# A change to a kernel

A Trainium2 kernel in Tile. Each change is traced through the code before it is run; then its result is given, and at the end why.

## The inputs

From the reference program:

~~~python
D_MODEL = 1024
BATCH = 1
SEQ = 1024
DEPTH = 2
GRID_W = 64
CTX_LEN = 256
N_MIXERS = 3
N_HEADS = 16
N_KV_HEADS = 4
HEAD_DIM = D_MODEL // N_HEADS
Q_PER_KV = N_HEADS // N_KV_HEADS
QKV_DIM = (N_HEADS + 2 * N_KV_HEADS) * HEAD_DIM
ATTN_SCALE = HEAD_DIM ** -0.5
ROPE_THETA = 10000.0
BLOCK_Q = 128
WINDOW = 128
NA_WIN_H = 8
NA_WIN_W = 16
N_GROUPS = 4
EXPERTS_PER_GROUP = 8
N_EXPERTS = N_GROUPS * EXPERTS_PER_GROUP
TOP_K_IN_GROUP = 2
EXPERT_HIDDEN = D_MODEL // 2
MOE_BLOCK = 128
NORM_EPS = 1e-6
NEG_INF = -1e30
N_A_LAYERS = (DEPTH + N_MIXERS - 1) // N_MIXERS
N_B_LAYERS = (DEPTH + N_MIXERS - 2) // N_MIXERS
N_C_LAYERS = DEPTH // N_MIXERS
kernel_name = 'hybrid_dit_window_dense_natten_hmoe'
_drawn_inputs = setup_inputs
def setup_inputs(seed: int = 0) -> dict:
    key = jax.random.key(seed)
    ks = jax.random.split(key, 24)
    def nrm(k, shape, s):
        return jax.random.normal(k, shape, jnp.float32) * s
    d, f, hd = D_MODEL, EXPERT_HIDDEN, N_HEADS * HEAD_DIM
    return {
        'x': nrm(ks[0], (BATCH, SEQ, d), 1.0),
        'c': nrm(ks[1], (BATCH, d), 1.0),
        'ctx': nrm(ks[2], (BATCH, CTX_LEN, d), 1.0),
        'c_ctx': nrm(ks[3], (d,), 1.0),
        'w_ada': nrm(ks[4], (DEPTH, d, 6 * d), 0.5 * d ** -0.5),
        'b_ada': nrm(ks[5], (DEPTH, 6 * d), 0.02),
        'g_attn': 1.0 + nrm(ks[6], (DEPTH, d), 0.05),
        'w_qkv': nrm(ks[7], (DEPTH, d, QKV_DIM), d ** -0.5),
        'w_o': nrm(ks[8], (DEPTH, hd, d), hd ** -0.5),
        'sink_a': nrm(ks[9], (N_A_LAYERS, N_HEADS), 1.0),
        'gq_b': 1.0 + nrm(ks[10], (N_B_LAYERS, HEAD_DIM), 0.05),
        'gk_b': 1.0 + nrm(ks[11], (N_B_LAYERS, HEAD_DIM), 0.05),
        'rpb_c': nrm(ks[12], (N_C_LAYERS, N_HEADS, 2 * NA_WIN_H - 1, 2 * NA_WIN_W - 1), 0.5),
        'g_ffn': 1.0 + nrm(ks[13], (DEPTH, d), 0.05),
        'w_group': nrm(ks[14], (DEPTH, d, N_GROUPS), d ** -0.5),
        'b_group': nrm(ks[15], (DEPTH, N_GROUPS), 0.01),
        'w_router': nrm(ks[16], (DEPTH, d, N_EXPERTS), d ** -0.5),
        'b_router': nrm(ks[17], (DEPTH, N_EXPERTS), 0.01),
        'w_gate': nrm(ks[18], (DEPTH, N_EXPERTS, d, f), d ** -0.5),
        'w_up': nrm(ks[19], (DEPTH, N_EXPERTS, d, f), d ** -0.5),
        'w_down': nrm(ks[20], (DEPTH, N_EXPERTS, f, d), f ** -0.5),
        'g_final': 1.0 + nrm(ks[21], (d,), 0.05),
    }
def setup_inputs(seed=0):
    import zlib
    import numpy as np
    out = dict(_drawn_inputs(seed))
    spreads = {}
    factors = {'g_attn': 6.578,
     'sink_a': 8.0,
     'gq_b': 8.0,
     'gk_b': 8.0,
     'b_group': 8.0,
     'b_router': 6.091}
    for name, (base, spread) in spreads.items():
        noise = np.random.default_rng([zlib.crc32(name.encode()), seed]).standard_normal(out[name].shape)
        drawn = base * np.exp(spread * noise) if base else spread * noise
        out[name] = __import__('jax').numpy.asarray(drawn.astype(out[name].dtype))
    for name, factor in factors.items():
        out[name] = (out[name] * factor).astype(out[name].dtype)
    return out
~~~

## The kernel

This version passes the check below. Parts that the changes do not touch are left out, as marked.

~~~python
from contextlib import ExitStack
import numpy as np
import concourse.bass as bass
import concourse.tile as tile
from concourse import mybir
from concourse.bass import ds
from concourse.masks import make_identity
F32 = mybir.dt.float32
F32R = mybir.dt.float32r
BF16 = mybir.dt.bfloat16
I32 = mybir.dt.int32
U32 = mybir.dt.uint32
# ... lines 13 to 17 left out
P = 128
D = 1024
KD = D // P
SEQ = 1024
CTX = 256
NLAT = SEQ // P
NCTX = CTX // P
NT = NLAT + NCTX
H = 16
KV = 4
HD = 64
# ... lines 29 to 34 left out
def rope_tables():
# ... lines 36 to 38 left out
    quarter = HD // 4
# ... lines 40 to 46 left out
def run(steps):
    while True:
        try:
            next(steps)
        except StopIteration as end:
            return end.value
def together(*many):
    many = list(many)
    while many:
        for g in list(many):
            try:
                next(g)
# ... lines 59 to 63 left out
    def tile(self, shape, dt, name, **kw):
        return self.tiles[name] if name in self.tiles else self.pool.tile(shape, dt, name=name, **kw)
class Kernel:
# ... lines 67 to 73 left out
    def pool(self, ctx, name, bufs=1, **kw):
        return ctx.enter_context(self.tc.tile_pool(name=name, bufs=bufs, reuse_waits="tile", **kw))
    def run(self):
        with ExitStack() as ctx:
            self.cp = self.pool(ctx, "consts")
            self.dram = self.pool(ctx, "scratch", space=DRAM)
            self.consts()
            self.mod = [self.scratch(f"mod{i}", [2, 6 * D], F32) for i in range(2)]
            self.x1 = [self.scratch(f"x1_{i}", [NT * P, D], F32) for i in range(2)]
            self.x2 = self.scratch("x2", [SEQ, D], F32)
            self.hf = [self.scratch(f"hf{i}", [NT * P, D], F32) for i in range(2)]
            self.y = [self.scratch(f"y{i}", [2 * NT * P, D], F32) for i in range(2)]
            self.lst = [self.scratch(f"lst{i}", [NT * P * NE, 4], I32) for i in range(2)]
            self.hT = [[self.scratch(f"hT{i}_{t}", [P, 2 * KD * P], F32) for t in range(NT)] for i in range(2)]
            self.qT = [[self.scratch(f"qT{i}_{t}", [P, 2, H * P], F32) for t in range(NT)] for i in range(2)]
            self.oT = [[self.scratch(f"oT{i}_{t}", [P, KD * P], F32) for t in range(NT)] for i in range(2)]
            for i in range(2):
                self.layer(i)
            self.final()
    def consts(self):
# ... lines 94 to 96 left out
        self.identR = cp.tile([P, P], F32R, name="identR")
        nc.vector.tensor_copy(self.identR, self.identF)
# ... lines 99 to 124 left out
        self.cos = cp.tile([P, NLAT, HD], F32, name="cos")
        nc.scalar.dma_start(self.cos, A["rope_cos"].rearrange("(t p) d -> p t d", p=P))
        self.sin = cp.tile([P, NLAT, HD], F32, name="sin")
# ... lines 128 to 146 left out
        self.sink = cp.tile([P, H], F32, name="sink")
        nc.scalar.dma_start(self.sink, bass.AP(tensor=sk.tensor, offset=sk.offset, ap=[[0, P], [1, H]]))
        self.sink3 = cp.tile([65, H], BF16, name="sink3")
        nc.vector.memset(self.sink3, 0.0)
        part = cp.tile([65, H], BF16, name="sinkp")
        for r in range(3):
            nc.vector.tensor_copy(part, self.sink[:65])
            nc.vector.tensor_copy(self.sink3[32 * r:32 * r + 1], part[32 * r:32 * r + 1])
            nc.vector.tensor_tensor(self.sink[:65], self.sink[:65], part, op=OP.subtract)
# ... lines 156 to 164 left out
    def ada_start(self):
        nc, tc, A = self.nc, self.tc, self.A
        with tc.tile_pool(name="c2p", bufs=1) as sb, tc.tile_pool(name="c2q", bufs=1, space=PSUM) as ps:
# ... lines 168 to 175 left out
    def ada_block(self, i, B, wp, sb, ps):
        nc, A = self.nc, self.A
        w_ada, b_ada = A["w_ada"], A["b_ada"]
        st = {}
        def step(k):
            if k == 0:
                st["pm"] = ps.tile([P, 512], F32, name="pm", bufs=1)
                st["b"] = sb.tile([P, 512], F32, name="bA", bufs=1)
                for g in range(4):
                    nc.sync.dma_start(st["b"][32 * g:32 * g + 2],
# ... lines 186 to 189 left out
            for g in range(4):
                nc.tensor.matmul(st["pm"][32 * g:32 * g + 2, :], lhsT=self.cT[:, k:2 * KD:KD],
                                 rhs=w[:, g * 512:(g + 1) * 512], start=(k == 0), stop=(k == KD - 1),
                                 tile_position=(0, 32 * g))
            if k == KD - 1:
                m = sb.tile([P, 512], F32, name="mA", bufs=1)
                for g in range(4):
                    r = slice(32 * g, 32 * g + 2)
                    nc.vector.tensor_tensor(m[r], st["pm"][r], st["b"][r], op=OP.add)
                    nc.sync.dma_start(self.mod[i][:, B * 2048 + g * 512:B * 2048 + (g + 1) * 512], m[r])
        return [lambda k=k: step(k) for k in range(KD)]
    def split(self, hi, lo, src):
        self.nc.scalar.activation(hi, src, AF.Copy)
        self.nc.vector.tensor_tensor(lo, src, hi.bitcast(F32), op=OP.subtract)
# ... lines 204 to 230 left out
    def head_rms(self, pool, q, nh, gb):
        nc = self.nc
        q3 = q.rearrange("p (h d) -> p h d", d=HD)
        sq = pool.tile([P, nh * HD], F32, name="sq", bufs=1)
        nc.scalar.activation(sq, q, AF.Square)
        yield
        ss = pool.tile([P, nh], F32, name="ssh")
        nc.vector.tensor_reduce(ss, sq.rearrange("p (h d) -> p h d", d=HD), axis=AX.X, op=OP.add)
        yield
        r = self.rstd(pool, ss, HD, nh, "rstdh")
        yield
        nc.vector.tensor_tensor(q3, q3, r[:, :, None].to_broadcast([P, nh, HD]), op=OP.mult)
        yield
        nc.gpsimd.tensor_tensor(q3, q3, gb[:, None, :].to_broadcast([P, nh, HD]), op=OP.mult)
    def rope(self, pool, q, t, nh, name):
        nc = self.nc
        r = pool.tile([P, nh * HD], F32, name=name)
        s = pool.tile([P, nh * HD], F32, name="sq", bufs=1)
        v = lambda a: a.rearrange("p (h d) -> p h d", d=HD)
        cb = self.cos[:, t, None, :].to_broadcast([P, nh, HD])
        nc.gpsimd.tensor_tensor(v(r), v(q), cb, op=OP.mult)
        w = lambda a, j: a.rearrange("p (h c j d) -> p h c j d", c=2, j=2, d=16)[:, :, :, j, :]
        for j in range(2):
            sb = self.sin[:, t, :].rearrange("p (c j d) -> p c j d", c=2, j=2)[:, None, :, j, :]
            nc.vector.tensor_tensor(w(s, j), w(q, 1 - j), sb.to_broadcast([P, nh, 2, 16]), op=OP.mult)
        yield
        nc.vector.tensor_tensor(r, r, s, op=OP.add)
        return r
    def layer(self, i):
        with ExitStack() as c3, ExitStack() as c4:
          with ExitStack() as ctx:
            kvp = self.pool(ctx, f"kv{i}")
            self.KT = kvp.tile([P, 2, KV, NT * P], F32R, name="KT")
            self.V = kvp.tile([P, NT, KV * HD], F32, name="V")
# ... lines 265 to 271 left out
            with ExitStack() as c2:
                self.wq = [None, None]
                half = lambda b: self.pool(c2, f"wq{i}_{b}").tile([P, 2, KD // 2, H * HD], F32R, name="wq")
# ... lines 275 to 290 left out
    def worow(self, i, c):
        src = self.A["w_o"][i].rearrange("(q s j d) n -> q s d j n", q=2, s=2, j=4, d=HD)
# ... lines 293 to 316 left out
    def combine(self, i, t, pool, gt):
# ... lines 318 to 322 left out
        yield
        nc.scalar.activation(y[:, 0, :], y[:, 0, :], AF.Copy, scale=self.wts[i][:, t, 0:1])
        yield
        nc.vector.scalar_tensor_tensor(y[:, 1, :], y[:, 1, :], self.wts[i][:, t, 1:2], y[:, 0, :],
                                       op0=OP.mult, op1=OP.add)
        yield
        nc.gpsimd.tensor_tensor(y[:, 1, :], y[:, 1, :], gt, op=OP.mult)
        yield
        nc.vector.tensor_tensor(x, x, y[:, 1, :], op=OP.add)
        return x
    def keys(self, i):
        nc, tc, A = self.nc, self.tc, self.A
        with ExitStack() as ctx:
            wp = self.pool(ctx, f"kw{i}", side="right")
            st = self.pool(ctx, f"kst{i}", 2, side="right")
# ... lines 338 to 341 left out
            if i:
                gk = self.bcast(wp, A["gk_b"][0], HD, "gk")
                gt = [self.bcast(wp, self.mod[0][v, 5 * D:6 * D], D, f"gt{v}") for v in range(2)]
            def load(t):
                v = int(t >= NLAT)
                if i == 0:
                    x = sb.tile([P, D], F32, name="x")
                    src = A["ctx"][0, (t - NLAT) * P:(t - NLAT + 1) * P, :] if v else A["x"][0, t * P:(t + 1) * P, :]
                    nc.sync.dma_start(x, src)
                else:
                    x = yield from self.combine(0, t, sb, gt[v])
# ... lines 353 to 355 left out
                yield
            def norm(t):
# ... lines 358 to 363 left out
                yield
                r = self.rstd(sb, ss, D, 1, "rstd")
                yield
                nc.vector.tensor_scalar(X[t], x, r, None, op0=OP.mult)
                yield
            def turn(t):
                v = int(t >= NLAT)
                x = X.pop(t)
# ... lines 372 to 376 left out
                yield
# ... lines 378 to 384 left out
                yield
                HL[t] = hl = sb.tile([P, 2, KD, P], F32R, name="hl")
                nc.scalar.activation(hl[:, 0], h, AF.Copy)
                yield
# ... lines 389 to 391 left out
                yield
            def product(t):
                hl = HL.pop(t)
                pk = ps.tile([P, 512], F32, name="pk")
                for k in range(KD):
                    self.mm3(pk, hl, w, k, slice(0, 512), k == 0, k == KD - 1)
                    if k % 2:
                        yield
                PK[t] = pk
            def post(t):
                v = int(t >= NLAT)
                pk = PK.pop(t)
                nc.scalar.activation(self.V[:, t, :], pk[:, KV * HD:], AF.Copy)
                kk = sb.tile([P, KV * HD], F32, name="kk")
                nc.scalar.activation(kk, pk[:, :KV * HD], AF.Copy)
                yield
                if i:
                    yield from self.head_rms(sb, kk, KV, gk)
                    yield
                if not v:
                    kk = yield from self.rope(sb, kk, t, KV, "kr")
                    yield
                k2 = sb.tile([P, 2, KV, 2, HD], F32R, name="k2")
                kb = kk.rearrange("p (h d) -> p h d", d=HD)[:, :, None, :].to_broadcast([P, KV, 2, HD])
                nc.vector.tensor_copy(k2[:, 0], kb)
                c = 1 if i else 2
                nc.vector.tensor_tensor(k2[:, 1, :, :c], kb[:, :, :c], k2[:, 0, :, :c].bitcast(F32), op=OP.subtract)
                if i:
                    nc.vector.tensor_copy(k2[:, 1, :, 1, :8], self.ones8[:, None, :].to_broadcast([P, KV, 8]))
                K2[t] = k2
                yield
            def turn_keys(t):
                k2 = K2.pop(t)
                pT = ps.tile([P, 2, KV, P], F32R, name="pT", bufs=1)
                for a in range(2):
                    m = 72 if a and i else P
                    for g in range(KV):
                        nc.tensor.transpose(pT[:m, a, g, :], k2[:, a, g].rearrange("p c d -> p (c d)")[:, :m], self.identR)
                    yield
                    nc.scalar.activation(self.KT[:m, a, :, t * P:(t + 1) * P], pT[:m, a].bitcast(F32), AF.Copy)
                yield
            if i == 0:
                run(load(0))
                run(load(1))
                run(norm(0))
                run(turn(0))
                w = self.load_split(wp, st, A["w_qkv"][i][:, H * HD:], 2 * KV * HD, "wkv")
                run(norm(1))
                run(turn(1))
                for t in range(NT):
                    if t + 2 < NT:
                        run(load(t + 2))
                    run(product(t))
                    if t + 2 < NT:
                        run(norm(t + 2))
                        run(turn(t + 2))
                    run(post(t))
                    run(turn_keys(t))
                    if 1 <= t <= KD:
                        self.load_wq(i, st, t - 1)
                return
            stages = ((turn, 1), (product, 0), (turn_keys, -2), (post, -1), (norm, 2), (load, 3))
            for t in range(-3, NT + 2):
                if t == -1:
                    w = self.load_split(wp, st, A["w_qkv"][i][:, H * HD:], 2 * KV * HD, "wkv")
                together(*[f(t + d) for f, d in stages if 0 <= t + d < NT])
                if 1 <= t <= 4:
                    self.load_wq(i, st, t - 1)
    def load_wq(self, i, stage, k, name="raw"):
        raw = stage.tile([P, H * HD], F32, name=name)
        self.nc.sync.dma_start(raw, self.A["w_qkv"][i][k * P:(k + 1) * P, :H * HD])
        w = self.wq[k // 4]
        self.split(w[:, 0, k % 4, :], w[:, 1, k % 4, :], raw)
    def queries(self, i):
        nc, tc, A = self.nc, self.tc, self.A
        nq = NT if i == 0 else NLAT
        with ExitStack() as ctx:
            wp = self.pool(ctx, f"qc{i}")
            sb = self.pool(ctx, f"qb{i}", 2)
            ps = self.pool(ctx, f"qp{i}", 2, space=PSUM)
            if i:
# ... lines 473 to 478 stand in the diff
            def load(t):
                HL[t] = sb.tile([P, 2, KD, P], F32R, name="hl")
                nc.sync.dma_start(HL[t].rearrange("p a k n -> p (a k n)").bitcast(F32), self.hT[i][t])
            def product(t):
                hl = HL.pop(t)
                PQ[t] = pq = ps.tile([P, D], F32, name="pq")
                for k in range(KD):
# ... lines 486 to 491 stand in the diff
                return q
# ... lines 493 to 532 stand in the diff
        nc = self.nc
        st = {}
        def norm():
            if i:
# ... lines 537 to 556 stand in the diff
            yield parts(rot)
            for b in range(0, H, nh):
                yield turn(rot, b)
    def attention(self, i):
        nc, tc = self.nc, self.tc
        nq = NT if i == 0 else NLAT
        G = 4 if i == 0 else 2
        width = 1024 if i == 0 else 1536
        with ExitStack() as ctx:
            sb = self.pool(ctx, f"ab{i}", 2)
            ps = self.pool(ctx, f"ap{i}", 2, space=PSUM)
            bg = []
            if i == 0:
                wada = self.pool(ctx, "adaw", 2)
                for a, B in ((0, 1), (0, 2), (1, 0), (1, 1), (1, 2)):
                    bg += self.ada_block(a, B, wada, sb, ps)
            order = [0, nq - 1] + list(range(1, nq - 1))
            units = [(t, 2 * pair + s, g0, j) for t in order for pair in range(2) for g0 in range(0, 4, G)
                     for s in range(2) for j in range(G)]
            QT, OT, PTS, PR, SOFT = {}, {}, {}, {}, {}
            def keytiles(t):
                if t >= NLAT:
                    return []
                return list(range(max(0, t - 1), min(NLAT, t + 2))) if i == 0 else list(range(NLAT))
            place = lambda rot: sb.tile([P, H, P], F32R, name=f"qt{rot}")
            def load(t):
                for rot in range(2 if t < NLAT else 1):
                    QT[t, rot] = place(rot)
                    nc.sync.dma_start(QT[t, rot].rearrange("p h n -> p (h n)").bitcast(F32), self.qT[i][t][:, rot, :])
            def scores(u):
                t, kv, g0, j = u
                h = kv * 4 + g0 + j
                kt = keytiles(t)
                nr = len(kt) * P
                nk = nr + CTX
                off = 512 - nr if i == 0 else 0
                st = {}
                def rot(c):
                    if c == 0:
                        st["S"] = ps.tile([P, width], F32, name="S")
                    S = st["S"]
                    k0 = kt[0] * P + c
                    n = min(512, nr - c)
                    if i == 0:
                        m0 = kt[0] - t + 1
                        nc.tensor.matmul(S[:, off:off + nr], lhsT=self.identB,
                                         rhs=self.mask[:, m0:m0 + len(kt), :].rearrange("p a n -> p (a n)"),
                                         start=True, stop=False)
                    for a in range(2):
                        nc.tensor.matmul(S[:, off + c:off + c + n], lhsT=QT[t, 1][:, h, :],
                                         rhs=self.KT[:, a, kv, k0:k0 + n], start=(a == 0 and i == 1), stop=(a == 1))
                def last():
                    if not nr:
                        st["S"] = ps.tile([P, width], F32, name="S")
                    S = st["S"]
                    for a in range(2):
                        nc.tensor.matmul(S[:, off + nr:off + nk], lhsT=QT[t, 0][:, h, :],
                                         rhs=self.KT[:, a, kv, SEQ:SEQ + CTX], start=(a == 0), stop=(a == 1))
                    if i == 0:
                        nc.tensor.matmul(S[:, off + nk:off + nk + 1], lhsT=self.onesB[:65, :],
                                         rhs=self.sink3[:, h:h + 1], start=True, stop=True)
                    S = S[:, off:off + nk + 1 - i]
                    s4 = sb.tile([P, 2], F32, name="s4", bufs=5)
                    st.update(S=S, nm=s4[:, 0:1], su=s4[:, 1:2])
                def top():
                    nc.vector.tensor_reduce(st["nm"], st["S"], axis=AX.X, op=OP.max, negate=True)
                def expo():
                    st["p"] = sb.tile([P, nk + 1 - i], F32, name="p", bufs=5)
                    nc.scalar.activation(st["p"], st["S"], AF.Exp, bias=st["nm"], accum_out=st["su"])
                def norm():
                    nc.vector.reciprocal(st["su"], st["su"])
                    nc.vector.tensor_scalar(st["p"][:, :nk], st["p"][:, :nk], st["su"], None, op0=OP.mult)
                    PR[u] = st["p"]
                SOFT[u] = (top, expo, norm)
                return [lambda c=c: rot(c) for c in range(0, nr, 512)] + [last]
            def transposes(u):
                t, kv, g0, j = u
                tiles = keytiles(t) + [NLAT, NLAT + 1]
                n = len(tiles)
                cuts = {2: [0, 2], 4: [0, 2, 4], 5: [0, 3, 5], 10: [0, 4, 8, 10]}[n]
# ... lines 637 to 640 left out
                p = PR.pop(u)
                PT = PTS[g, s]
                def part(a):
                    lo, hi = cuts[a], cuts[a + 1]
                    pT = ps.tile([P, 4, P], F32, name="pT", bufs=2 if i == 0 else 1)
                    for c in range(lo, hi):
                        nc.tensor.transpose(pT[:, c - lo, :], p[:, c * P:(c + 1) * P], self.identF)
                    out[a] = pT
                def evict(a):
                    lo, hi = cuts[a], cuts[a + 1]
                    dst = PT[:, lo:hi, j * P:(j + 1) * P]
                    if i and a == 1:
                        nc.vector.tensor_copy(dst, out[a][:, :hi - lo, :])
                    else:
                        nc.scalar.activation(dst, out[a][:, :hi - lo, :], AF.Copy)
# ... lines 656 to 658 left out
                return [(lambda a=a: part(a), lambda a=a: evict(a)) for a in range(len(cuts) - 1)]
            def values(g, tiles):
                t, pair, g0 = g
                st = {}
                def step(j):
                    if j == 0:
                        st["po"] = ps.tile([P, G * P], F32, name="po", bufs=1)
                    po = st["po"]
                    for s in range(2):
                        kv = 2 * pair + s
                        nc.tensor.matmul(po[64 * s:64 * s + 64, :],
                                         lhsT=self.V[:, tiles[j], kv * HD:(kv + 1) * HD],
# ... lines 671 to 677 left out
                    if c + G == KD:
                        nc.sync.dma_start(self.oT[i][t], OT.pop(t).rearrange("p c n -> p (c n)"))
# ... lines 680 to 686 left out
            given = Given(sb, {"q2": two[0].rearrange("p a n -> p (a n)").bitcast(F32R)
                               .rearrange("p (h a d) -> p h a d", h=H, a=2),
                               "sq": two[1][:, 0, :], "qr": two[1][:, 1, :]})
            turning = self.query_steps(i, nq - 1, self.last_q, given, place,
                                       lambda: ps.tile([P, 4, P], F32, name="pT", bufs=2 if i == 0 else 1).bitcast(F32R),
                                       4, lambda rot, qt: QT.update({(nq - 1, rot): qt}))
            SK = 3
            TURN = {3: 1, 4: 1, 6: 2, 7: 2, 8: 1, 11: 2, 12: 2}
            for n in range(len(units) + SK):
                sp = scores(units[n]) if n < len(units) else []
                tp = transposes(units[n - SK]) if n >= SK else []
                for _ in range(TURN.get(n, 0)):
                    run(next(turning, iter(())))
                if n < len(units) and n and n % H == 0 and n // H + 1 < nq:
                    load(order[n // H + 1])
                take = -(-len(pending) // (2 * G - (n - SK) % (2 * G)))
                pv = [pending.pop(0) for _ in range(min(take, len(pending)))]
                if bg and n % 3 == 1:
                    bg.pop(0)()
# ... lines 706 to 708 left out
                for a in range(na):
# ... lines 710 to 715 left out
                    if a == 0 and 2 <= n <= len(units) + 1:
                        SOFT.pop(units[n - 2])[2]()
# ... lines 718 to 731 left out
    def dense(self, i):
        nc, tc = self.nc, self.tc
        with ExitStack() as ctx:
# ... lines 735 to 737 left out
            order = [0, 1, NLAT - 1] + list(range(2, NLAT - 1))
# ... lines 739 to 746 left out
            place = lambda rot: sb.tile([P, H, P], F32R, name=f"qt{rot}")
            def load(t):
                for rot in range(2):
                    QT[t, rot] = place(rot)
                    nc.sync.dma_start(QT[t, rot].rearrange("p h n -> p (h n)").bitcast(F32), self.qT[i][t][:, rot, :])
            def again(n):
                t, pair = pairs[n]
                QS[n] = sb.tile([72, 2, 8, P], F32R, name="qs")
                for rot in range(2):
                    src = QT[t, rot][:64, 8 * pair:8 * pair + 8, :]
                    if n == 0 and rot:
                        nc.scalar.activation(QS[n][:64, rot], src.bitcast(F32), AF.Copy)
                    else:
                        nc.sync.dma_start(QS[n][:64, rot].bitcast(F32), src.bitcast(F32))
            def natural(n, h):
                t, pair = pairs[n]
                kv = 2 * pair + h // 4
                S = ps.tile([P, SEQ + CTX], F32, name="S")
                for c, m, rot in ((0, 512, 1), (512, 512, 1), (SEQ, CTX, 0)):
                    nc.tensor.matmul(S[:, c:c + m], lhsT=QT[t, rot][:, 8 * pair + h, :],
                                     rhs=self.KT[:, 0, kv, c:c + m], start=True, stop=True)
                if h == 0:
                    MX[n] = sb.tile([P, 8], F32, name="mx")
                return lambda: nc.vector.tensor_reduce(MX[n][:, h:h + 1], S, axis=AX.X, op=OP.max, negate=True)
            def scores(n, j):
                t, pair = pairs[n]
                rot = int(j < NLAT)
                b = ps.tile([P, 2, 512], F32, name="T", bufs=2)
                for s in range(2):
                    kv, c = 2 * pair + s, slice(j * P, (j + 1) * P)
                    q = QT[t, rot][:, 8 * pair + 4 * s:8 * pair + 4 * s + 4, :].rearrange("p h q -> p (h q)")
                    nc.tensor.matmul(b[:, s], lhsT=self.KT[:, 0, kv, c], rhs=q, start=True, stop=False)
                    q = QS[n][:, rot, 4 * s:4 * s + 4, :].rearrange("p h q -> p (h q)")
# ... lines 780 to 782 left out
            def values(n, j):
                if j == 0:
                    PO[n] = ps.tile([P, 512], F32, name="po")
                for s in range(2):
                    kv = 2 * pairs[n][1] + s
                    nc.tensor.matmul(PO[n][64 * s:64 * s + 64, :], lhsT=self.V[:, j, kv * HD:(kv + 1) * HD],
# ... lines 789 to 809 left out
            def out(n):
# ... lines 811 to 814 left out
                nc.scalar.activation(OT[t][:, 4 * pair:4 * pair + 4, :], PO.pop(n).rearrange("p (g q) -> p g q", g=4),
                                     AF.Copy)
            def total(n, b):
# ... lines 818 to 820 left out
                if n < len(pairs) - 1:
                    nc.scalar.activation(SUM[n], b[:, :512], AF.Copy)
# ... lines 823 to 826 left out
            def divide(n):
                t, pair = pairs[n]
                o = OT[t][:, 4 * pair:4 * pair + 4, :]
                nc.vector.tensor_tensor(o, o, SUM.pop(n).rearrange("p (g q) -> p g q", g=4), op=OP.mult)
                if pair:
                    nc.sync.dma_start(self.oT[i][t], OT.pop(t).rearrange("p c n -> p (c n)"))
            QT[0, 0], QT[0, 1] = self.first_q
            spare = [self.wop.tile([P, 2, D], F32, name=f"fq{j}") for j in range(2)]
            given = Given(sb, {"q2": spare[0].rearrange("p a n -> p (a n)").bitcast(F32R)
                               .rearrange("p (h a d) -> p h a d", h=H, a=2),
# ... lines 837 to 839 left out
            turning = self.query_steps(i, NLAT - 1, self.last_q, given, place,
                                       lambda: ps.tile([P, 4, P], F32, name="T", bufs=2).bitcast(F32R),
                                       4, lambda rot, qt: QT.update({(NLAT - 1, rot): qt}))
            turning = (None for steps in turning for _ in steps)
# ... lines 844 to 849 left out
            for n in range(N + 1):
                if n >= 4 and n % 2 == 0 and n // 2 + 1 < NLAT:
                    load(order[n // 2 + 1])
                for j in range(NT if n < N else 1):
# ... lines 854 to 858 left out
                    if n + 1 < N:
                        if j < 8:
                            after.append(natural(n + 1, j))
# ... lines 862 to 884 left out
                    if n < 3:
                        next(turning, None)
# ... lines 887 to 892 left out
    def project(self, i):
        nc, tc, A = self.nc, self.tc, self.A
        nt = NT if i == 0 else NLAT
        nv = 2 if i == 0 else 1
        with ExitStack() as ctx:
# ... lines 898 to 901 left out
            def load(t):
                v = int(t >= NLAT)
# ... lines 904 to 908 left out
                else:
                    src = A["ctx"][0, (t - NLAT) * P:(t - NLAT + 1) * P, :] if v else A["x"][0, t * P:(t + 1) * P, :]
# ... lines 911 to 913 left out
            def product(t):
                ol = O.pop(t)
                PO[t] = po = ps.tile([P, D], F32, name="po")
                for k in range(KD):
                    for n in range(2):
                        s = slice(n * 512, (n + 1) * 512)
                        self.mm3(po[:, s], ol, wo, k, s, k == 0, k == KD - 1)
            def post(t):
                v = int(t >= NLAT)
                x = X.pop(t)
                g = sb.tile([P, D], F32, name="g")
                nc.vector.tensor_tensor(g, PO.pop(t), gta[v], op=OP.mult)
                nc.vector.tensor_tensor(x, x, g, op=OP.add)
                nc.sync.dma_start(self.x1[i][t * P:(t + 1) * P, :], x)
                r = self.row_rstd(sb, x)
                hh = sb.tile([P, D], F32, name="hh")
                nc.vector.scalar_tensor_tensor(hh, x, r, gf[v], op0=OP.mult, op1=OP.mult)
                nc.gpsimd.tensor_tensor(hh, hh, shf[v], op=OP.add)
                nc.sync.dma_start(self.hf[i][t * P:(t + 1) * P, :], hh)
                pt = ps.tile([P, KD, P], F32, name="pt", bufs=1)
                for k in range(KD):
                    nc.tensor.transpose(pt[:, k, :], hh[:, k * P:(k + 1) * P], self.identF)
                hT = sb.tile([P, KD, P], F32, name="hT")
                nc.scalar.activation(hT[:, :4], pt[:, :4], AF.Copy)
                nc.vector.tensor_copy(hT[:, 4:], pt[:, 4:])
                pr = ps.tile([P, P], F32, name="pl", bufs=1)
                for k in range(KD):
                    nc.tensor.matmul(pr[:40, :], lhsT=wr[:, k, :], rhs=hT[:, k, :], start=(k == 0), stop=(k == KD - 1))
                lt = sb.tile([40, P], F32, name="lt")
                nc.vector.tensor_copy(lt, pr[:40, :])
                pl = ps.tile([P, 40], F32, name="pl", bufs=1)
                nc.tensor.transpose(pl, lt, self.identF[:40, :40])
                self.route(i, t, sb, ps, pl, br, macc, dl, plist, V, late, t == nt - 1)
# ... lines 947 to 968 left out
            late = wp.tile([P, nt, 2, 32], BF16, name="late")
# ... lines 970 to 973 left out
            for t in range(nt):
                product(t)
# ... lines 976 to 979 left out
                if t:
                    post(t - 1)
            post(nt - 1)
# ... lines 983 to 997 left out
    def route(self, i, t, sb, ps, pl, br, macc, dl, plist, V, late, last):
# ... lines 999 to 1035 left out
        for k in range(2):
# ... lines 1037 to 1039 left out
            nc.vector.tensor_scalar(late[:, t, k], self.slots[:, P:], rk[:, k:k + 1], None, op0=OP.is_equal)
            nc.tensor.matmul(plist[:, 0, :], lhsT=R[:, k], rhs=V[:, t, k].rearrange("p c e -> p (c e)"),
                             start=(t == 0 and k == 0), stop=(last and k == 1))
        if last:
            self.lists(sb, plist, 0, self.list0)
            for b in range(2 * t + 2):
                for g in range(4):
                    nc.tensor.matmul(plist[32 * g:32 * g + 32, 1, :], lhsT=late[:, b // 2, b % 2],
# ... lines 1048 to 1080 left out
    def moe(self, i):
        nc, tc, A = self.nc, self.tc, self.A
        nt = NT if i == 0 else NLAT
        AHEAD = 4
        raw = self.raw
        with ExitStack() as ctx:
# ... lines 1087 to 1145 left out
            def product(out, x, w, cols, first, last):
                nc.tensor.matmul(out, lhsT=x[:, 0], rhs=w[:, 0, cols], start=first, stop=False)
                nc.tensor.matmul(out, lhsT=x[:, 0], rhs=w[:, 1, cols], start=False, stop=False)
                nc.tensor.matmul(out, lhsT=x[:, 1], rhs=w[:, 0, cols], start=False, stop=last)
            def gate_up(e, c, halves=(0, 1)):
                a, r = divmod(c, 4)
                w = hl[e, c].rearrange("p a (k n) -> p a k n", n=HID)
                for b in halves if a else (0,):
# ... lines 1154 to 1156 left out
                    for k in range(2):
                        kk = 2 * r + k
                        product(pg[e, a, b], xT[e][:, :, kk], w[:, :, k], slice(b * n, b * n + n), kk == 0, kk == KD - 1)
# ... lines 1160 to 1164 left out
            def further(e, idx):
# ... lines 1166 to 1188 left out
                nc.scalar.activation(yo, py, AF.Copy)
# ... lines 1190 to 1239 left out
            for e in range(NE):
# ... lines 1241 to 1259 left out
                nc.scalar.activation(hT[:, 0, :2], ph[:, :2], AF.Copy)
# ... lines 1261 to 1265 left out
                nc.scalar.activation(hT[:, 0, 2:], ph[:, 2:], AF.Copy)
# ... lines 1267 to 1269 left out
                py = ps.tile([P, D], F32, name="py")
                for k in range(4):
                    for n in range(2):
                        cols = slice(n * 512, (n + 1) * 512)
                        product(py[:, cols], hT[:, :, k], hl[e, 8 + k], cols, k == 0, k == 3)
# ... lines 1275 to 1277 left out
                nc.scalar.activation(yo, py, AF.Copy)
                scatter(yo, list0[:, 1, e:e + 1])
                ahead()
    def final(self):
        nc, tc, A = self.nc, self.tc, self.A
        with tc.tile_pool(name="fw", bufs=1) as wp, tc.tile_pool(name="fb", bufs=3) as sb:
            gt = self.bcast(wp, self.mod[1][0, 5 * D:6 * D], D, "gt")
            gf = self.bcast(wp, A["g_final"], D, "gf")
            for t in range(NLAT):
                x = run(self.combine(1, t, sb, gt))
# ... lines 1288 to 1292 left out
def kernel(**inputs):
# ... lines 1294 to 1302 left out
    with tile.TileContext(nc) as tc:
        Kernel(tc, aps, out).run()
    r = _run(nc, [arrays], core_ids=[0])
    return r.results[0]["out_0"]
~~~

## The check

Each version is built for the chip and then run in the instruction-level simulator with its race detector on. The run must end, and the outputs must be finite and agree with the reference within bounds. A version can fail by a data race, a semaphore race, a deadlock, NaN or inf, wrong values, a read of memory that it has not written, or a refusal by the build. The simulator fills memory that was never written with NaN and refuses most reads of bytes that still belong to an earlier tile. Tile gives a tile its slot at its first write; tiles of one tag take their slots in the order in which the code first writes them, while other ready work may be reordered; a deadlock over slots is found when the kernel is built.

## Change 1, to the kernel above

~~~diff
--- before.py
+++ after.py
@@ -473,6 +473,7 @@
                 self.gq = self.bcast(self.qp, A["gq_b"][0], HD, "gq")
                 nc.vector.tensor_scalar(self.gq, self.gq, HD ** -0.5, None, op0=OP.mult)
             HL, PQ = {}, {}
+            tops_left = iter(())
             if i:
                 for k in range(4, KD):
                     self.load_wq(i, sb, k, "qr")
@@ -486,6 +487,7 @@
                     for n in range(2):
                         s = slice(n * 512, (n + 1) * 512)
                         self.mm3(pq[:, s], hl, self.wq[k // 4], k, s, k == 0, k == KD - 1, k % 4)
+                    yield
             def copy(t):
                 q = self.qp.tile([P, D], F32, name="q")
                 nc.scalar.activation(q, PQ.pop(t), AF.Copy, scale=1.0 if i else HD ** -0.5)
@@ -493,40 +495,54 @@
             def post(t):
                 def turned(rot, qt):
                     nc.sync.dma_start(self.qT[i][t][:, rot, :], qt.rearrange("p h n -> p (h n)").bitcast(F32))
-                nh = 4 if i else H // 2
                 place = lambda rot: sb.tile([P, H, P], F32R, name="qt")
-                part = lambda: ps.tile([P, nh, P], F32R, name="pT")
-                for steps in self.query_steps(i, t, copy(t), sb, place, part, nh, turned):
-                    run(steps)
+                part = lambda: ps.tile([P, 4, P], F32R, name="pT", bufs=2 if i else 4)
+                steps = list(self.query_steps(i, t, copy(t), sb, place, part, 4, turned))
+                before = (0, 1, 6) if t < NLAT else (0, 1)
+                for k in before:
+                    run(steps[k])
+                return [f for k, f in enumerate(steps) if k not in before]
             def natural(h):
                 for c, m, rot in ((0, 512, 1), (512, 512, 1), (SEQ, CTX, 0)):
                     S = ps.tile([P, 512], F32, name="S")
                     nc.tensor.matmul(S[:, :m], lhsT=self.first_q[rot][:, h, :], rhs=self.KT[:, 0, h // 4, c:c + m],
                                      start=True, stop=True)
                     nc.vector.tensor_reduce(tops[:, h, c // 512:c // 512 + 1], S[:, :m], axis=AX.X, op=OP.max, negate=True)
+                    yield
             if i:
                 tops = wp.tile([P, 8, 3], F32, name="tops")
+                tops_left = (None for h in range(8) for _ in natural(h))
                 self.first_top = self.qp.tile([P, 8], F32, name="top")
             load(0)
             load(1)
+            turns = []
             for t in range(nq):
-                product(t)
+                late = turns
+                if t:
+                    turns = post(t - 1)
+                for k, _ in enumerate(product(t)):
+                    if k >= 6:
+                        late = late + turns[:1]
+                        del turns[:1]
+                    if late:
+                        run(late.pop(0))
+                    if t >= 3 and k in (0,1,2,4,5):
+                        next(tops_left, None)
+                for f in late:
+                    run(f)
                 if t + 2 < nq:
                     load(t + 2)
-                if t:
-                    post(t - 1)
-                if i and t >= 2:
-                    for h in range(8):
-                        if 2 + h * (nq - 2) // 8 == t:
-                            natural(h)
-                if t == (1 if i else nq - 1):
+                if t == (2 if i else nq - 1):
                     self.first_q = []
                     for rot in range(2):
                         qt = self.fqp.tile([P, 2, D], F32, name=f"fq{rot}")
                         qt = qt.rearrange("p a n -> p (a n)").bitcast(F32R)
                         nc.sync.dma_start(qt.bitcast(F32), self.qT[i][0][:, rot, :])
                         self.first_q.append(qt.rearrange("p (h n) -> p h n", h=H))
+            for f in turns:
+                run(f)
             if i:
+                run(tops_left)
                 nc.vector.tensor_reduce(self.first_top, tops, axis=AX.X, op=OP.min)
             self.last_q = copy(nq - 1)
     def query_steps(self, i, t, q, pool, place, part, nh, then):
@@ -537,20 +553,22 @@
                 yield from self.head_rms(pool, q, H, self.gq)
         def parts(rot):
             src = (yield from self.rope(pool, q, t, H, "qr")) if rot else q
-            st["q2"] = pool.tile([P, H, 2, HD], F32R, name="q2", bufs=2)
-            hi, lo = st["q2"][:, :, 0, :], st["q2"][:, :, 1, :]
+            q2 = pool.tile([P, H, 2, HD], F32R, name="q2", bufs=2)
+            hi, lo = q2[:, :, 0, :], q2[:, :, 1, :]
             src = src.rearrange("p (h d) -> p h d", d=HD)
             nc.vector.tensor_copy(hi, src)
             yield
             nc.vector.tensor_tensor(lo, src, hi.bitcast(F32), op=OP.subtract)
-            st["qt"] = place(rot)
+            st[rot] = q2, place(rot)
+            yield
         def turn(rot, b):
             pT = part()
+            q2, qt = st[rot]
             for j in range(nh):
-                nc.tensor.transpose(pT[:, j, :], st["q2"][:, b + j].rearrange("p a d -> p (a d)"), self.identR)
-            nc.scalar.activation(st["qt"][:, b:b + nh, :], pT.bitcast(F32), AF.Copy)
+                nc.tensor.transpose(pT[:, j, :], q2[:, b + j].rearrange("p a d -> p (a d)"), self.identR)
+            nc.scalar.activation(qt[:, b:b + nh, :], pT.bitcast(F32), AF.Copy)
             if b + nh == H:
-                then(rot, st["qt"])
+                then(rot, qt)
             yield
         yield norm()
         for rot in range(2 if t < NLAT else 1):
~~~

### Trace

1. The hunks, in order.
- (a) `queries`: new `tops_left = iter(())`.
- (b) `product` becomes a generator with one `yield` per k, so 8 per tile.
- (c) `post` now uses nh = 4 for both layers. `pT` is `[P, 4, P]` with bufs 2 for i=1 and 4 for i=0. Steps 0, 1 and 6 run at once and the turns are returned.
- (d) `natural` yields after each reduce. `tops_left` becomes a generator over 8 heads times 3 chunks.
- (e) The main loop calls `post(t - 1)` before `product(t)` and spreads turns and score maxima over k. The `first_q` load for i=1 moves from t==1 to t==2. Leftovers are drained after the loop.
- (f) `query_steps`: `q2` and `qt` are held per rot in `st[rot]`, and `parts` gains a trailing `yield`. This also reaches attention and dense.

2. PSUM space in `queries`. `pq` is 1024 × 4 = 4096 bytes, 2 banks, with 2 bufs: 4 banks. For i=0, `pT` is 4 × 128 × 4 = 2048 bytes, 1 bank × 4 = 4, total 8. For i=1, `pT` takes 2 and `S` takes 2, total 8. The Trainium skill's PSUM page gives 8 banks of 2 KiB. It fits exactly, and no SBUF shape or buffer count grows.

3. Step indices. With nh=4, `query_steps` yields norm (0), parts(0) (1), turns 2 to 5, parts(1) (6), turns 7 to 10. `before = (0, 1, 6)` is exactly norm and both parts. For t ≥ NLAT there are 6 steps and (0, 1) is right. `list(...)` only creates generator objects; `st[rot]` is set when parts runs, before any turn reads it. parts(1) reads `q` after norm, and `rope` writes its own `r` and `s`, so running it before rot 0's turns leaves its source intact.

4. Loop by hand.
- t=0: both lists are empty; product(0) only.
- t=1: late is empty and post(0) returns 8 turns. k=6 and k=7 move one each into `late` and run them; 6 remain.
- t=2: late holds those 6 and `turns` is post(1)'s 8. k=0 to 5 run the six, k=6 and 7 run two of the new ones.
- Middle, t=5: the same six plus two.
- i=0, t=9: the six of tile 7 run, then two of tile 8's four; `for f in turns` runs the last two.
- i=1, t=7: tile 5's six, then two of tile 6's; six run after the loop.

`late = late + turns[:1]` makes a new list before `del`, so even the t=0 alias loses no item. Each turn runs once and in order.

5. Is `q2` overwritten too early? Its tag has 2 slots. At t=5, parts(0) of tile 4 is coded while tile 3's rot-0 turns for b=8 and b=12 are still to be coded, at k=0 and 1. Those turns hold a Python reference to the old tile object. The slot is given at first write, after release by all accessors, which include these later transposes. The new `tensor_copy(hi, src)` therefore waits, and the data are safe. What remains is whether that wait can close a cycle.

6. Slot cycle for `q2`. q2(4, rot 0) needs tile 3's transposes b=8 and 12. They need q2(3, 0), already written, and `pT` slots. A `pT` slot needs the ScalarE eviction into qt(3, 0). qt(3, 1) needs the qt(2, 1) slot, released by its DMA to `qT`. None of these needs q2(4, ·). Likewise q2(4, 1) waits for the rot-1 turns at k=2 to 5, which need only q2(3, 1). product(5) needs a `pq` slot: pq(3) was freed by copy(3), and copy(4) does not need q2(4, ·). The chain always goes back to an earlier tile.

7. Does `S` close the cycle on the engine queues? In strict code order for i=1, at t=5, VectorE would hold parts(1)'s copy, waiting for the turn at k=5, in front of the reduce for the `S` of k=0. TensorE at k=2 would need a third `S`, which waits for that reduce. That would be a cycle under literal code order. The rule here is narrower: tiles of one tag keep the order of their first writes, and other ready work may be reordered. The reduce is a read of `S` into the already allocated `tops`; it is ready while the q2 copy has no slot, so it can be placed first. Its dependencies are QK matmul, `first_q` and `KT`, none of them on q2(4, ·). The dependency graph is acyclic, though this is the riskiest spot.

8. Other tags held by the delayed parts. `sq` with bufs=1 is used by `head_rms`, then `rope`; each is released by its reduce or add, not by a turn. `qr` is released by the hi and lo operations. Those of tile 4 wait for tile 3's turns, and no turn needs `qr` or `q`. The buffer count of `self.qp` is left out, but even with one slot the next `copy` waits only for norm and the parts of the tile before, which step 6 shows to progress. Closed.

9. `first_q` for i=1. It reads `self.qT[i][0][:, rot, :]` at the end of t=2. Tile 0's eight turns are two at t=1 and six at k=0 to 5 of t=2, with `then(0, qt)` and `then(1, qt)` among them. Both DRAM writes are coded before the read. With the load left at t==1 they would not have been. For i=0 the read at t=9 is long after tile 0.

10. `natural` and `tops`. Pulls start at t=3, after `first_q` is set. Five per tile over t=3 to 7 makes 25, and 8 × 3 = 24 are needed. c // 512 gives 0, 1, 2, so all of `[P, 8, 3]` is written before `tensor_reduce(self.first_top, ...)`. The later `run(tops_left)` meets an exhausted generator and returns. For i=0 `tops_left` is an empty iterator, and `next(..., None)` is safe.

11. Do transposes inside an open accumulation disturb it? product(t) holds two `pq` groups open, one per 512-column bank. `pT` and `S` are separate tiles in separate banks, so `pq` bits survive. The two halves of `pq` also occupy different banks. F32R transposes go to an F32R tile and are evicted through `bitcast(F32)`, as four-byte data.

12. Reach into attention: `run(next(turning, iter(())))` exhausts each step, so the extra yield costs nothing. `Given` returns one `q2` for both rots, yet for i=0 tile nq-1 has t ≥ NLAT, so only parts(0) and its turns run; in dense the order is parts(0), its turns, parts(1), its turns, and the overwrite follows the reads.

13. Reach into dense: `turning` is flattened, one `next` per yield. Formerly norm 4, parts(0) 1, turns 4, parts(1) 2, turns 4: 15. Now 17. The printed `if n < 3: next(turning, None)` stands in the j body, giving 3 × 10 = 30 pulls. The last turn comes at about n=1, j=6. `order = [0, 1, NLAT - 1]` first needs tile 7's queries for pair n=4, whose `natural` runs at n=3. The two-tick delay fits. Lines 862 to 884 are left out, but nothing printed makes the pull conditional on a smaller count.

14. End of `queries`. The drained turns write `qT` for tile nq-2; tile nq-1 goes through `self.last_q = copy(nq - 1)`, whose `pq` was completed by the fully consumed `enumerate(product(t))`. Every later `load` in attention or dense reads a written `qT`.

15. Weighing. No missing write, wrong index, bank excess or shared accumulation bank was found. The riskiest access is the q2 write of tile t-1 coded ahead of tile t-2's last transposes, together with the `S` reduces behind it; the released-slot dependency and the reordering of ready work close it, since `turn` needs only `st[rot]` of its own tile. The forecast is a pass, with a slot deadlock as the main residual risk.

Verdict before the run: it passes the check (chance of passing: 82 in 100).

### Result

The version passed the check.

## Why change 1 passed

A near version produced NaN or inf:

~~~text
NonfiniteError: qT1_0_179 has 262144 nan elements, 100%
~~~

From that version to this one:

~~~diff
--- before.py
+++ after.py
@@ -474,5 +474,5 @@
                 nc.vector.tensor_scalar(self.gq, self.gq, HD ** -0.5, None, op0=OP.mult)
             HL, PQ = {}, {}
-            heads = list(range(8))
+            tops_left = iter(())
             if i:
                 for k in range(4, KD):
@@ -509,6 +509,8 @@
                                      start=True, stop=True)
                     nc.vector.tensor_reduce(tops[:, h, c // 512:c // 512 + 1], S[:, :m], axis=AX.X, op=OP.max, negate=True)
+                    yield
             if i:
                 tops = wp.tile([P, 8, 3], F32, name="tops")
+                tops_left = (None for h in range(8) for _ in natural(h))
                 self.first_top = self.qp.tile([P, 8], F32, name="top")
             load(0)
@@ -520,16 +522,16 @@
                     turns = post(t - 1)
                 for k, _ in enumerate(product(t)):
-                    if k >= 4:
+                    if k >= 6:
                         late = late + turns[:1]
                         del turns[:1]
                     if late:
                         run(late.pop(0))
-                    if i and t >= 2 and k in (2, 6) and len(heads):
-                        natural(heads.pop(0))
+                    if t >= 3 and k in (0,1,2,4,5):
+                        next(tops_left, None)
                 for f in late:
                     run(f)
                 if t + 2 < nq:
                     load(t + 2)
-                if t == (1 if i else nq - 1):
+                if t == (2 if i else nq - 1):
                     self.first_q = []
                     for rot in range(2):
@@ -541,6 +543,5 @@
                 run(f)
             if i:
-                for h in heads:
-                    natural(h)
+                run(tops_left)
                 nc.vector.tensor_reduce(self.first_top, tops, axis=AX.X, op=OP.min)
             self.last_q = copy(nq - 1)
~~~

The easiest place to break is the DRAM round trip of tile 0's queries for i = 1. The rule comes from the code: the read of `self.qT[i][0][:, rot, :]` must be coded after `then(rot, qt)` has stored that half, and `then` runs only in the turn where `b + nh == H`. `post(0)` returns eight turns. Here k = 6 and 7 of t = 1 run two, and k = 0 to 5 of t = 2 run the other six. The line `if t == (2 if i else nq - 1):` stands after them, so both halves are stored. `t >= 3` starts the maxima only once `self.first_q` exists.

The near version used `k >= 4`. That ran four turns at t = 1, exactly rot 0's, and `if t == (1 if i else nq - 1):` then read both halves. Rot 1's turns came at t = 2. The message names `qT1_0_179` with 262144 NaN elements, 100%. One half of `[P, 2, H * P]` is 128 × 2048 = 262144, so the unwritten half is very likely rot 1. Tile orders only accesses already traced, so a later write cannot feed this read. Before the change, `post(t - 1)` ran every turn at once, which protected the load at t = 1.

On a chip. No chip run of this version is shown, and a pass in the simulator leaves that open.

The trace in hindsight. The forecast was right. Step 9 decided it: it counted tile 0's two plus six turns against the load at the end of t = 2, and said that a load at t==1 would come too early, which the near run bears out. Step 4's turn counts and step 10's 25 pulls for 24 maxima recount correctly. 

Step 15 ranked the `q2` and `S` slot cycle of steps 5 to 7 as riskiest. The pass settles that the build found no such deadlock; step 7 leans on the stated freedom to reorder ready work. Steps 8 and 13 rest partly on left-out lines (the `self.qp` buffer count, lines 862 to 884), and the pass settles both for the simulator.

To carry over. When work that ends in a DRAM store is split into deferred pieces, count in which iteration the last piece of each half runs, and check that every readback of that tensor is coded after it.
